# A change to a kernel

A Trainium2 kernel in raw Bass. Each change is traced through the code before it is run; then its result is given, and at the end why.

## The inputs

From the reference program:

~~~python
D_MODEL = 1024
BATCH = 1
SEQ = 1024
DEPTH = 2
DEC_BATCH = 8
DEC_SEQ = 4
PAST_LEN = 8192
PAGE_SIZE = 128
MIX_WIDTH = D_MODEL
MLA_DIM = MIX_WIDTH // 2
RWKV_DIM = MIX_WIDTH // 4
CONV_DIM = MIX_WIDTH - MLA_DIM - RWKV_DIM
MLA_HEADS = 8
MLA_V_DIM = MLA_DIM // MLA_HEADS
MLA_NOPE_DIM = 64
MLA_ROPE_DIM = 32
MLA_Q_RANK = 192
MLA_KV_RANK = 128
ROPE_THETA = 10000.0
ATTN_SCALE = (MLA_NOPE_DIM + MLA_ROPE_DIM) ** -0.5
Q_BLOCK = 128
RWKV_HEAD_DIM = 64
RWKV_HEADS = RWKV_DIM // RWKV_HEAD_DIM
DECAY_LORA = 64
ICLR_LORA = 64
GATE_LORA = 128
GN_EPS = 64e-5
CONV_WIDTH = 3
MLA_PROJ = MLA_Q_RANK + MLA_KV_RANK + MLA_ROPE_DIM
RWKV_PROJ = 3 * RWKV_DIM + DECAY_LORA + ICLR_LORA + GATE_LORA
CONV_PROJ = 3 * CONV_DIM
IN_COLS = MLA_PROJ + RWKV_PROJ + CONV_PROJ
N_GROUPS = 4
EXPERTS_PER_GROUP = 8
N_EXPERTS = N_GROUPS * EXPERTS_PER_GROUP
TOP_K = 2
EXPERT_FF = 256
MOE_BLOCK = 128
ALPHA = (2 * DEPTH) ** 0.25
BETA = (8 * DEPTH) ** -0.25
LN_EPS = 1e-5
RMS_EPS = 1e-6
~~~

The reference program's inputs, by name, type and shape:

~~~text
x_prompt: float32 [1, 1024, 1024]
x_sample: float32 [8, 4, 1024]
cache_ckv: float32 [2, 640, 128, 128]
cache_krope: float32 [2, 640, 128, 32]
state_wkv: float32 [2, 8, 4, 64, 64]
state_shift: float32 [2, 8, 1024]
state_conv: float32 [2, 8, 2, 256]
page_table: int32 [8, 64]
ln_in_g: float32 [1024]
ln_in_b: float32 [1024]
w_in: float32 [2, 1024, 2144]
g_qn: float32 [2, 192]
w_uq: float32 [2, 192, 8, 96]
g_kvn: float32 [2, 128]
w_uk: float32 [2, 128, 8, 64]
w_uv: float32 [2, 128, 8, 64]
mu_shift: float32 [2, 1024]
w0: float32 [2, 256]
w_decay: float32 [2, 64, 256]
a0: float32 [2, 256]
w_iclr: float32 [2, 64, 256]
w_gate_out: float32 [2, 128, 256]
k_k: float32 [2, 256]
k_a: float32 [2, 256]
r_k: float32 [2, 4, 64]
lnx_g: float32 [2, 256]
lnx_b: float32 [2, 256]
conv_w: float32 [2, 3, 256]
w_out: float32 [2, 1024, 1024]
ln1_g: float32 [2, 1024]
ln1_b: float32 [2, 1024]
w_group_router: float32 [2, 1024, 4]
b_group_router: float32 [2, 4]
w_expert_router: float32 [2, 1024, 32]
b_expert_router: float32 [2, 32]
w_exp_gate: float32 [2, 32, 1024, 256]
w_exp_up: float32 [2, 32, 1024, 256]
w_exp_down: float32 [2, 32, 256, 1024]
ln2_g: float32 [2, 1024]
ln2_b: float32 [2, 1024]
~~~

## The kernel

This version passes the check below. Parts that the changes do not touch are left out, as marked.

~~~python
from contextlib import ExitStack
import math
import numpy as np
import concourse.bass as bass
from concourse import mybir
F32 = mybir.dt.float32
I32 = mybir.dt.int32
ACT = mybir.ActivationFunctionType
ALU = mybir.AluOpType
AX = mybir.AxisListType
ds = bass.ds
L, D, P = 2, 1024, 128
SEQ, NB, NT = 1024, 8, 4
NPT = SEQ // P
TILES = NPT + 1
WS = NB * NT
# ... lines 17 to 27 left out
NE, FF, BLK = 32, 256, 64
NBLK = -(-TOK * 2 // BLK) - 1 + NE
NPAIR = NBLK // 2
CAP = NBLK * BLK
A_SLOTS, B_SLOTS = 2, 4
SLOT, SLOT0 = 6144, 0
SKIP = L * NE * P
# ... lines 35 to 46 left out
C_HSEL = C_EYE + 64
C_SEL4 = C_HSEL + 2
C_NEWM = C_SEL4 + 32
C_ROWM = C_NEWM + NB * WS
C_REV = C_ROWM + NB
C_VALID = C_REV + NE
C_PMOD = C_VALID + TILES
C_MH = C_PMOD + 1
C_OWNA, C_OWNB, C_PREVB = (C_MH + 1 + NPAIR * k for k in range(3))
# ... lines 56 to 62 stand in the diff
Q_END = Q_TOK + 2 * TILES
def routing_constants():
    c = np.zeros((P, Q_END), np.float32)
    c[:, Q_COL:Q_COL + P] = np.arange(P) - P
# ... lines 67 to 75 left out
def constants():
    c = np.zeros((P, C_END), np.float32)
# ... lines 78 to 93 left out
    c[:, C_SEL4:C_SEL4 + 32] = r % 32 == np.arange(32)
# ... lines 95 to 101 left out
    c[:, C_REV:C_REV + NE] = NE - np.arange(NE)
# ... lines 103 to 106 left out
    pair = np.arange(NPAIR)
    c[:, C_OWNA:C_OWNA + NPAIR] = SLOT0 + SLOT * (pair % A_SLOTS)
    c[:, C_OWNB:C_OWNB + NPAIR] = SLOT0 + SLOT * (A_SLOTS + pair % B_SLOTS)
    c[:, C_PREVB:C_PREVB + NPAIR] = SLOT0 + SLOT * (A_SLOTS + (pair - 1) % B_SLOTS)
# ... lines 111 to 116 stand in the diff
    freq = (np.float32(10000.0) ** (-np.arange(16, dtype=np.float32) / np.float32(16))).astype(np.float32)
    ang = (pos[:, None] * freq).astype(np.float32).astype(np.float64)
    t = np.zeros((TILES * P, 64), np.float32)
    t[:TOK, 0:16] = t[:TOK, 16:32] = np.cos(ang)
    t[:TOK, 32:48] = -np.sin(ang)
    t[:TOK, 48:64] = np.sin(ang)
    return t.reshape(TILES, P, 64)
# ... lines 124 to 128 left out
        self.sem, self.count, self.made = sem, {}, 0
    def plan(self, stage, steps):
        for s in steps:
            assert (stage, s) not in self.count, (stage, s)
            self.count[stage, s] = len(self.count) + 1
    def at(self, stage, step):
        return self.count[stage, step]
    def mark(self, stage, step):
        self.made += 1
        assert self.count[stage, step] == self.made, (stage, step, self.count[stage, step], self.made)
        return 1
# ... lines 140 to 163 left out
def plan(T):
    heads = range(NH)
    T["dve"].plan("init", ["zero", "idx"])
    for l in range(L + 1):
# ... lines 168 to 223 left out
        for n in range(TILES):
            T["pe"].plan(("out", l, n), ["q0"])
            if n:
                T["pe"].plan(("lg", l, n - 1), ["xT"])
# ... lines 228 to 230 left out
            T["act"].plan(("out", l, n), ["xT", "lg"])
            T["dve"].plan(("out", l, n), ["h0"])
            if n == TILES - 1:
                T["dve"].plan(("route", l), ["E6"])
            T["dve"].plan(("out", l, n), ["h1", "v", "x"])
            T["pool"].plan(("out", l, n), ["rstd"])
        T["pe"].plan(("lg", l, NPT), ["xT", "lg"])
# ... lines 238 to 252 stand in the diff
def build(nc, a, o, scratch):
    with ExitStack() as ctx:
        def sem(name):
            return ctx.enter_context(nc.semaphore(name))
        T = {n: Track(sem(n + "_done")) for n in "pe act dve pool pe_a act_a dve_a pool_a pe_b act_b dve_b pe_s act_s dve_s".split()}
        plan(T)
        pe_m, act_m, dve_m, pool_m, pe_a, act_a, dve_a, pool_a, pe_b, act_b, dve_b, pe_s, act_s, dve_s = T.values()
        three, four = range(3), range(4)
# ... lines 261 to 264 left out
        pd_out, pm_out = [sem(f"pd_out{u}") for u in four], [sem(f"pm_out{u}") for u in range(2)]
        xs_in, cv_in, row_in, rows_out, st_out = (sem(n) for n in ("xs_in", "cv_in", "row_in", "rows_out", "st_out"))
        mixA_out, mixS_out, mixC_out = sem("mixA_out"), sem("mixS_out"), sem("mixC_out")
        ckv_in, kr_in = [sem(f"ckv_in{u}") for u in four], [sem(f"kr_in{u}") for u in range(2)]
        rcst_in, w_out_s, ln1_in, mixT_in, hx_in, x_out = sem("rcst_in"), sem("w_out_s"), sem("ln1_in"), [sem(f"mixT_in{u}") for u in three], [sem(f"hx_in{u}") for u in three], sem("x_out")
        xb_in, yb_out = [sem("xb_in0"), sem("xb_in1")], sem("yb_out")
        guA_in, dnA_in = ([sem(f"{n}A_in{u}") for u in range(A_SLOTS)] for n in ("gu", "dn"))
        guB_in, dnB_in = ([sem(f"{n}B_in{u}") for u in range(B_SLOTS)] for n in ("gu", "dn"))
        def sb(name, shape, dt=F32, scope=ctx):
            return scope.enter_context(nc.sbuf_tensor(name, shape, dt))
        cst = sb("cst", [P, C_END])
        ident, ones = cst[:, C_ID:C_ID + P], cst[:, C_ONES:C_ONES + P]
# ... lines 277 to 279 left out
        gates, m8, den, rden, negm = sb("gates", [P, 2, TILES]), sb("m8", [P, 8]), sb("den", [P, 8]), sb("rden", [P, 8]), sb("negm", [P, 8])
        gn, ss, bon = sb("gn", [P, 16]), sb("ss", [P, 4]), sb("bon", [P, 4])
        smax, snmx, sneg, sden, sdn = sb("smax", [P, 8]), sb("snmx", [32, 8]), sb("sneg", [P, 8]), sb("sden", [P, 8]), sb("sdn", [32, 8])
# ... lines 283 to 289 stand in the diff
        with ExitStack() as s:
            c_a, c_b, c_x, c_h = ([sb(f"c_{n}{u}", [P, D], scope=s) for u in three] for n in "abxh")
            lnr = sb("lnr", [P, 2 * D], scope=s)
            w_in = sb("w_in", [P, 8, COLS], scope=s)
            hTg, hTs = [sb(f"hT{g}", [P, 8, 512], scope=s) for g in range(2)], sb("hTs", [P, 8, WS], scope=s)
# ... lines 295 to 318 left out
        with ExitStack() as s:
            w_out = sb("w_out", [P, 8, D], scope=s)
            o_mixT, o_h = ([sb(f"o_{n}{u}", [P, D], scope=s) for u in three] for n in ("mixT", "h"))
            o_x, o_xT, lnr1 = sb("o_x", [P, D], scope=s), sb("o_xT", [P, D], scope=s), sb("lnr1", [P, 2 * D], scope=s)
            wr, lg = sb("wr", [P, 8, 36], scope=s), sb("lg", [P, TILES, 36], scope=s)
            r_t = [sb(f"r_t{k}", [P, 288], scope=s) for k in range(12)]
            r_pos, r_cnt, r_be = sb("r_pos", [P, 6 * TILES], scope=s), sb("r_cnt", [P, NE, NCB], scope=s), sb("r_be", [64, 64], scope=s)
# ... lines 326 to 335 stand in the diff
        X = [grams[:, 512 * k:512 * k + 512].rearrange("p (h t) -> p h t", h=4) for k in range(10)]
        gD, gDT, gX, gXT, gN, gM, gB, gK, gR, gRT = X
        wukT = grams[0:64, 0:8 * KR]
# ... lines 339 to 356 left out
        ps = ctx.enter_context(nc.psum_tensor("ps", [P, 4096], F32))
        pA, pB, pC, pD = (ps[:, 1024 * k:1024 * k + 1024] for k in range(4))
        bank = [ps[:, 512 * k:512 * k + 512] for k in range(8)]
        K, Q = bank[:4], bank[4:]
# ... lines 361 to 363 left out
        def bc(t, shape):
            return t.unsqueeze(len(shape) - 1).to_broadcast(shape)
# ... lines 366 to 375 left out
        xd, mixd, ybd, pd, pm = (scratch[n] for n in ("xd", "mixd", "ybd", "pd", "pm"))
        block = ctx.enter_context(nc.Block())
        @block.sync
        def _(sp):
# ... lines 380 to 391 left out
            def load_state(l):
                for dst, src in ((vec[:], "vec"), (shp[:].rearrange("p f t -> p (f t)"), "shp"), (cvs[:], "cvs")):
                    sp.dma_start(dst, a[src][l]).then_inc(state_in, 16)
                sp.dma_start(rows[:], a["rows"][l:l + 1].to_broadcast([P, R_END])).then_inc(state_in, 16)
            def load_norm(l):
                if l:
                    sp.wait_ge(act_m.sem, act_m.at(("moe", l - 1), f"dn{NPAIR - 1}"))
                    sp.wait_ge(dve_m.sem, dve_m.at(("moe", l - 1), f"yb{NPAIR - 1}"))
                    sp.wait_ge(yb_out, 16 * NPAIR * l)
                gb = ("ln_in", 0) if l == 0 else ("ln2", l - 1)
                sp.dma_start(lnr[:], a[gb[0]][gb[1]:gb[1] + 1].to_broadcast([P, 2 * D])).then_inc(lnr_in, 16)
# ... lines 403 to 415 left out
            def store_rows_in(l, t):
                W = P if t < NPT else WS
                sp.wait_ge(act_m.sem, act_m.at(("proj", l), f"M{t}"))
# ... lines 419 to 454 left out
            def begin_output(l):
# ... lines 456 to 464 left out
                for k in range(1, 7):
                    sp.dma_start(w_out[:, k, :], a["w_out"][l][:, D * k:D * k + D]).then_inc(w_out_s, 16)
# ... lines 467 to 474 left out
            sp.dma_start(cst[:], a["cst"]).then_inc(consts_in, 16)
            sp.dma_start(flat(pidx), a["pidx"]).then_inc(consts_in, 16)
            for l in range(L):
# ... lines 478 to 518 left out
                for k in (0, 7):
                    sp.dma_start(w_out[:, k, :], a["w_out"][l][:, D * k:D * k + D]).then_inc(w_out_s, 16)
                sp.wait_ge(mixC_out, 16 * TILES * (l + 1))
                sp.wait_ge(pe_b.sem, pe_b.at(("satt", l, NB - 1), "v2"))
                sp.dma_start(lnr1[:], a["ln1"][l:l + 1].to_broadcast([P, 2 * D])).then_inc(ln1_in, 16)
# ... lines 524 to 542 left out
                sp.wait_ge(dve_m.sem, dve_m.at(("route", l), "rows"))
                if l + 1 < L:
                    sp.wait_ge(act_m.sem, act_m.at(("moe", l), "dn8"))
# ... lines 546 to 554 left out
        def _(pool):
            def rsqrt(x, shape):
                mh = cst[:shape[0], C_MH:C_MH + 1]
                return pool.tensor_tensor(x, x, mh.to_broadcast(shape), ALU.pow)
# ... lines 559 to 576 left out
            def pages(l, b, g):
                u = g
                pool.indirect_dma_start(flat(ckvr[u]), None, a["cache_ckv"],
                                        bass.IndirectOffsetOnAxis(ap=pidx[:, l, 4 * b + g:4 * b + g + 1], axis=0)).then_inc(ckv_in[u], 16)
            def ropes(l, b, g):
                pool.indirect_dma_start(krr[g % 2][:], None, a["cache_kr"],
                                        bass.IndirectOffsetOnAxis(ap=pidx[:, l, 4 * b + g:4 * b + g + 1], axis=0)).then_inc(kr_in[g % 2], 16)
# ... lines 584 to 596 left out
                ropes(l, b, 2)
                pool.wait_ge(pe_b.sem, pe_b.at(k, "k4"))
                ropes(l, b, 3)
            def rows_in(l, p):
# ... lines 601 to 611 stand in the diff
                    return
                if p >= B_SLOTS:
                    pool.wait_ge(pe_m.sem, pe_m.at(("moe", l), f"gu{p - B_SLOTS + 1}"))
                fetch(wB[p % B_SLOTS][:, 0:4096], w_gu, rowB, p, guB_in[p % B_SLOTS])
            def guA(l, p):
                if p >= NPAIR:
                    return
                if p >= A_SLOTS:
                    pool.wait_ge(pe_m.sem, pe_m.at(("moe", l), f"gu{p - A_SLOTS}"))
                fetch(wA[p % A_SLOTS][:, 0:4096], w_gu, rowA, p, guA_in[p % A_SLOTS])
            def dnB(l, p):
                if p >= NPAIR:
                    return
                if p >= B_SLOTS:
                    pool.wait_ge(pe_m.sem, pe_m.at(("moe", l), f"dn{p - B_SLOTS + 1}"))
                fetch(wB[p % B_SLOTS][:, 4096:SLOT], w_dn, rowB, p, dnB_in[p % B_SLOTS])
            def dnA(l, p):
                if p >= NPAIR:
                    return
                if p >= A_SLOTS:
                    pool.wait_ge(pe_m.sem, pe_m.at(("moe", l), f"dn{p - A_SLOTS}"))
                fetch(wA[p % A_SLOTS][:, 4096:SLOT], w_dn, rowA, p, dnA_in[p % A_SLOTS])
            def gather(l, t):
                if t >= 3:
                    pool.wait_ge(dve_m.sem, dve_m.at(("norm", l, t - 3), "v"))
                for k, c in enumerate((c_a, c_b)):
                    pool.indirect_dma_start(c[t % 3][:], None, ybd[:], bass.IndirectOffsetOnAxis(ap=dga[:, TILES * k + t:TILES * k + t + 1], axis=0)).then_inc(ya_in[t % 3], 16)
            for t in range(TILES):
                ln_root(("norm", 0, t))
            for l in range(L):
# ... lines 642 to 657 left out
                pool.wait_ge(dve_m.sem, dve_m.at(("route", l), "rows"))
                guB(l, 0)
                guA(l, 0)
                pool.wait_ge(dve_m.sem, dve_m.at(("route", l), "ids"))
# ... lines 662 to 690 left out
        def _(pe):
            def tr(out, in_, w=P):
                s = w if isinstance(w, slice) else slice(0, w)
                return pe.transpose(out, in_, ident[s, s])
            def mm(out, lhsT, rhs, start, stop):
                return pe.matmul(out, lhsT, rhs, start=start, stop=stop, skip_group_check=True)
            def transposed_rows(l, t):
                W = P if t < NPT else WS
                pe.wait_ge(dve_m.sem, dve_m.at(("norm", l, t), "x"))
                if t >= 2:
                    pe.wait_ge(act_m.sem, act_m.at(("proj", l), f"h{t - 2}"))
                elif l:
                    pe.wait_ge(act_m.sem, act_m.at(("moe", l - 1), f"dn{NPAIR - 1}"))
# ... lines 704 to 707 left out
            def feature(l, g, f):
# ... lines 709 to 713 left out
                if f == 0:
                    pe.wait_ge(act_m.sem, act_m.at(("proj", l), f"h{4 * g + 3}"))
# ... lines 716 to 720 left out
            def latent_rows(l, t):
                if t >= 2:
                    pe.wait_ge(act_m.sem, act_m.at(("proj", l), f"M{t - 2}"))
                elif l:
                    pe.wait_ge(dve_m.sem, dve_m.at(("moe", l - 1), f"yb{NPAIR - 1}"))
# ... lines 726 to 732 left out
            def sample_features(l):
                pe.wait_ge(act_m.sem, act_m.at(("proj", l), "h8"))
                pe.wait_ge(act_m.sem, act_m.at(("proj", l), f"F1.{NF - 2}"))
# ... lines 736 to 740 left out
            def sample_features_T(l):
                pe.wait_ge(act_m.sem, act_m.at(("proj", l), "Ft"))
# ... lines 743 to 772 left out
            class Tile:
# ... lines 774 to 905 left out
                def sq(self, r):
# ... lines 907 to 912 left out
                    x, xT = (gD, gDT) if r % 2 == 0 else (gX, gXT)
# ... lines 914 to 916 left out
                def rr(self, r):
# ... lines 918 to 921 left out
                    x, xT = (gX, gXT) if r % 2 == 0 else (gD, gDT)
# ... lines 923 to 1293 left out
            class Output:
# ... lines 1295 to 1318 left out
                def turned(self, n):
                    l = self.l
                    pe.wait_ge(dve_m.sem, dve_m.at(("out", l, n), "x"))
                    if n:
                        pe.wait_ge(act_m.sem, act_m.at(("out", l, n - 1), "lg"))
                    else:
                        pe.wait_ge(act_s.sem, act_s.at(("sfin", l), "a"))
                    for k in range(8):
                        m = tr(K23[:, k * P:k * P + P], o_x[:, k * P:k * P + P])
                    m.then_inc(pe_m.sem, pe_m.mark(("lg", l, n), "xT"))
                def logits(self, n):
                    l = self.l
                    pe.wait_ge(act_m.sem, act_m.at(("out", l, n), "xT"))
# ... lines 1332 to 1336 left out
            def last_slot(l, t):
# ... lines 1338 to 1345 left out
                tr(K[3][0:8, 0:P], smax[:])
                done(tr(K[3][0:8, P:2 * P], sden[:]), "m")
                out.products(4)
                for h in range(NH):
# ... lines 1350 to 1363 left out
                    if h == 0:
                        pe.wait_ge(dve_s.sem, dve_s.at(k, "w"))
                        done(tr(K[3][:, 256:264], sfd[:, 0:P], 8), "wT")
# ... lines 1367 to 1374 left out
                pe.wait_ge(dve_m.sem, dve_m.at(("route", l), "E6"))
                mm(rank[:, 0:7 * NE], cst[:, C_LT:C_LT + P], chosen[:, 0:7 * NE], True, False)
                mm(rank[:, NE:7 * NE], ones, before[:, NE:7 * NE], False, True)
                out.turned(TILES - 1)
                out.logits(TILES - 1)
                pe.wait_ge(dve_m.sem, dve_m.at(("route", l), "E7"))
                mm(rank[:, 8 * NE:9 * NE], cst[:, C_LT:C_LT + P], chosen[:, 8 * NE:9 * NE], True, False)
                mm(rank[:, 8 * NE:9 * NE], ones, before[:, 8 * NE:9 * NE], False, True)
                mm(rank[:, 7 * NE:8 * NE], ones, before[:, 7 * NE:8 * NE], True, False)
                mm(Q[1][:, 64:64 + NE], ones, before[:, 7 * NE:8 * NE], True, False)
                pe.wait_ge(dve_m.sem, dve_m.at(("route", l), "E8"))
                mm(rank[:, 7 * NE:8 * NE], cst[:, C_LT:C_LT + P], chosen[:, 7 * NE:8 * NE], False, True)
                mm(Q[1][:, 64:64 + NE], ones, chosen[:, 7 * NE:8 * NE], False, True).then_inc(pe_m.sem, pe_m.mark(("route", l), "rank"))
                pe.wait_ge(dve_m.sem, dve_m.at(("route", l), "diag"))
                mm(Q[1][:, 0:64], ones[0:64], r_be[:], True, True).then_inc(pe_m.sem, pe_m.mark(("route", l), "be"))
                for c in range(2 * TILES):
                    g = 32 * (c % 4)
                    if c in (0, 8):
                        pe.wait_ge(dve_m.sem, dve_m.at(("route", l), f"oh{c // 8}"))
# ... lines 1394 to 1420 stand in the diff
                    for c in range(2):
                        m = tr(pC[:, c * P:c * P + P], hid[:, c * P:c * P + P])
                    m.then_inc(pe_m.sem, pe_m.mark(k, f"hT{p}"))
                def dn(p, at):
                    pe.wait_ge(act_m.sem, act_m.at(k, f"hT{p}"))
                    if p:
                        pe.wait_ge(act_m.sem, act_m.at(k, f"dn{p - 1}"))
                        pe.wait_ge(dve_m.sem, dve_m.at(k, f"yb{p - 1}"))
                    pe.wait_ge(dnB_in[p % B_SLOTS], 16 * (l * (NPAIR // B_SLOTS) + p // B_SLOTS + 1))
                    pe.wait_ge(dnA_in[p % A_SLOTS], 16 * (l * (NPAIR // A_SLOTS) + p // A_SLOTS + 1))
                    for q in range(2):
                        for c in range(2):
                            w = 4096 + 1024 * c + 512 * q
# ... lines 1434 to 1443 stand in the diff
                    if p + 1 < NPAIR:
                        at = slot_of(p + 1)
# ... lines 1446 to 1453 stand in the diff
                project(l)
                sample_tile(l)
                first_slot(l)
# ... lines 1457 to 1461 left out
        def _(act):
            def cp(out, in_):
                return act.activation(out, in_, ACT.Copy)
            def load_x(l, t):
                src = a["x"] if l == 0 else xd
# ... lines 1467 to 1469 left out
            def scaled(l, t):
                act.wait_ge(x_in[t % 3], 16 * (l * 3 + t // 3 + 1))
                act.activation(c_x[t % 3][:], c_x[t % 3][:], ACT.Copy, scale=ALPHA).then_inc(act_m.sem, act_m.mark(("norm", l, t), "ax"))
# ... lines 1473 to 1477 left out
            def transposed_rows(l, t):
# ... lines 1479 to 1484 left out
                m.then_inc(act_m.sem, act_m.mark(("proj", l), f"h{t}"))
            def conv_feature(l, g, f):
# ... lines 1487 to 1489 left out
                cp(stage[n % 4][:], bank[4 + n % 2]).then_inc(act_m.sem, act_m.mark(("proj", l), f"F{g}.{f}"))
            def latent_rows(l, t):
# ... lines 1492 to 1494 left out
                cp(mst[t % 2][:W], bank[6 + t % 2][:W, 0:MLA]).then_inc(act_m.sem, act_m.mark(("proj", l), f"M{t}"))
            def sample_features(l):
                act.wait_ge(pe_m.sem, pe_m.at(("proj", l), "Ft"))
                act.wait_ge(zero_out, 48)
                for j in four:
                    n = min(512, (NF - 4 * j) * P)
                    m = cp(stage[4][32 * j:32 * j + 32, 0:n], bank[4][32 * j:32 * j + 32, 0:n])
                m.then_inc(act_m.sem, act_m.mark(("proj", l), "Ft"))
            def sample_features_T(l):
# ... lines 1504 to 1509 left out
                cp(cvss[:, 4:6], v3(bank[3], 2, WS)).then_inc(act_m.sem, act_m.mark(("proj", l), "Fs"))
# ... lines 1511 to 1843 left out
            class Output:
                def __init__(self, l):
                    self.l, self.at = l, 0
                def turned(self, n):
                    l, i = self.l, OUT_ORDER[n]
                    act.wait_ge(dve_m.sem, dve_m.at(("out", l, n), "x"))
                    act.dma_start(xd[i * P:i * P + P], o_x[:]).then_inc(x_out, 16)
                    act.wait_ge(pe_m.sem, pe_m.at(("lg", l, n), "xT"))
                    cp(o_xT[:], K23).then_inc(act_m.sem, act_m.mark(("out", l, n), "xT"))
                def logits(self, n):
                    l, i = self.l, OUT_ORDER[n]
                    act.wait_ge(pe_m.sem, pe_m.at(("lg", l, n), "lg"))
                    cp(lg[:, i, :], K[2][:, 0:36]).then_inc(act_m.sem, act_m.mark(("out", l, n), "lg"))
# ... lines 1857 to 1885 left out
            def output(l):
                k = ("route", l)
                act.wait_ge(dve_m.sem, dve_m.at(k, "E8"))
                act.activation(r_g[:, 0:36], r_g[:, 0:36], ACT.Exp).then_inc(act_m.sem, act_m.mark(k, "e1"))
# ... lines 1890 to 1898 stand in the diff
                def hT(p):
                    act.wait_ge(pe_m.sem, pe_m.at(k, f"hT{p}"))
                    cp(hidT[:], pC[:, 0:256]).then_inc(act_m.sem, act_m.mark(k, f"hT{p}"))
                def dn(p):
                    act.wait_ge(pe_m.sem, pe_m.at(k, f"dn{p}"))
                    act.wait_ge(yb_out, 16 * (l * NPAIR + p))
                    cp(yb[:, 512:1024], pD[:, 512:1024]).then_inc(act_m.sem, act_m.mark(k, f"dn{p}"))
                def store(p):
# ... lines 1907 to 1915 stand in the diff
                    hT(p)
                    if p:
# ... lines 1918 to 1925 stand in the diff
                    load_x(l + 1, t)
            for t in three:
                load_x(0, t)
# ... lines 1929 to 1944 left out
        def _(dve):
# ... lines 1946 to 1955 left out
            def normalized(stage, x, out, g):
                u = stage[2] % 2
                dve.wait_ge(pool_m.sem, pool_m.at(stage, "rstd"))
                dve.scalar_tensor_tensor(out[:], x[:], lnt[:, u, 0:1], g[:, 0:D], ALU.subtract, ALU.mult)
                dve.drain()
                dve.scalar_tensor_tensor(out[:], out[:], lnt[:, u, 2:3], g[:, D:2 * D], ALU.mult, ALU.add)\
# ... lines 1962 to 1970 left out
            def norm_v(l, t):
# ... lines 1972 to 1974 left out
                else:
                    dve.wait_ge(ya_in[u], 32 * (3 * (l - 1) + t // 3 + 1))
                    dve.wait_ge(act_m.sem, act_m.at(("norm", l, t), "ax"))
# ... lines 1978 to 1999 left out
            def sample_features(l):
                dve.wait_ge(act_m.sem, act_m.at(("proj", l), "Fs"))
# ... lines 2002 to 2486 left out
            def choose(l, m, n, step=None):
# ... lines 2488 to 2506 left out
                dve.wait_ge(act_m.sem, act_m.at(("out", l, n - 1), "lg"))
# ... lines 2508 to 2538 left out
                if step:
                    done.then_inc(dve_m.sem, dve_m.mark(("route", l), step))
            class Output:
# ... lines 2542 to 2551 left out
                def norm(self, n):
# ... lines 2553 to 2558 left out
                    if n:
                        dve.wait_ge(pe_m.sem, pe_m.at(("lg", l, n - 1), "xT"))
# ... lines 2561 to 2615 left out
            def route(l):
                k_ = ("route", l)
                total = Q[1][:, 64:64 + NE]
                nb, end, first_row = (r_t[10][:, NE * k:NE * k + NE] for k in range(3))
                ended, blk = r_t[8][0:64, 0:NE], r_t[8][0:64, NE:NE + 1]
# ... lines 2621 to 2623 left out
                dve.wait_ge(pe_m.sem, pe_m.at(k_, "rank"))
                tt(r_cnt[:], bc(total, [P, NE, NCB]), rcst[:, Q_BLK:Q_BLK + NCB].unsqueeze(1).to_broadcast([P, NE, NCB]), ALU.is_gt)
# ... lines 2626 to 2628 left out
                dve.tensor_tensor_scan(end, ones[:, 0:NE], nb, 0.0, ALU.mult, ALU.add)
                dve.drain()
                tt(first_row, end, nb, ALU.subtract)
                dve.tensor_scalar(ended, end[0:64], cst[0:64, C_ROW:C_ROW + 1], None, ALU.is_le)
# ... lines 2633 to 2637 left out
                tt(dst, Q[0][:, 0:TILES * NE].rearrange("p (i e) -> p i e", i=TILES), first_row.unsqueeze(1).to_broadcast([P, TILES, NE]), ALU.add)
                dve.tensor_scalar(r_be[:], ident[0:64, 0:64], blk, None, ALU.mult).then_inc(dve_m.sem, dve_m.mark(k_, "diag"))
                dve.drain()
                spots = r_e[:].rearrange("p k (i e) -> p k i e", e=NE)
                tt(spots, spots, dst.unsqueeze(1).to_broadcast([P, 2, TILES, NE]), ALU.mult)
                dve.drain()
                pos, page, col = (r_pos[:, 2 * TILES * k:2 * TILES * k + 2 * TILES] for k in range(3))
                dve.tensor_reduce(pos, r_e[:].rearrange("p k (i e) -> p (k i) e", e=NE), AX.X, ALU.add)
                dve.wait_ge(pe_m.sem, pe_m.at(k_, "be"))
# ... lines 2647 to 2651 left out
                tt(r_page[:], bc(pos, [P, 2 * TILES, NPAIR + 1]), rcst[:, Q_PAIR:Q_PAIR + NPAIR + 1].unsqueeze(1).to_broadcast([P, 2 * TILES, NPAIR + 1]), ALU.is_ge)
# ... lines 2653 to 2655 left out
                dve.tensor_scalar(t_b, eB, float(NE), float(SKIP), ALU.is_ge, ALU.mult)
                dve.scalar_tensor_tensor(t_a, eB, float(P), erow[:].to_broadcast([P, NPAIR]), ALU.mult, ALU.add)
# ... lines 2658 to 2661 left out
                dve.scalar_tensor_tensor(t_c, eA, float(P), erow[:].to_broadcast([P, NPAIR]), ALU.mult, ALU.add)
                dve.drain()
                tt(sameP, own, sameB, ALU.subtract)
                dve.scalar_tensor_tensor(rowA[:], own, float(SKIP), t_c, ALU.mult, ALU.add).then_inc(dve_m.sem, dve_m.mark(k_, "rows"))
# ... lines 2666 to 2669 left out
                for k, (c, e) in enumerate(((0, 8), (8, 2 * TILES))):
                    tt(r_col[:, c:e, :], bc(col[:, c:e], [P, e - c, P]), rcst[:, Q_COL:Q_COL + P].unsqueeze(1).to_broadcast([P, e - c, P]), ALU.is_equal)\
                        .then_inc(dve_m.sem, dve_m.mark(k_, f"oh{k}"))
                dve.tensor_copy(dga[:], pos)
                dve.tensor_scalar(erow[:], erow[:], float(NE * P), None, ALU.add)
                g4 = r_g[:, 0:36].rearrange("p (i g) -> p i g", g=4)
                s0, s1, s2, s3, s4 = (r_g[:, 36 + 9 * k:45 + 9 * k] for k in range(5))
                dve.wait_ge(act_m.sem, act_m.at(k_, "e2"))
# ... lines 2678 to 2681 left out
                dve.drain()
                dve.reciprocal(s2, s0)
                dve.drain()
                tt(gates[:, 0, :], s2, cst[:, C_VALID:C_VALID + TILES], ALU.mult)
# ... lines 2686 to 2692 stand in the diff
                tt(sameB, sameB, cst[:, C_OWNB:C_OWNB + NPAIR], ALU.mult)
                tt(sameP, sameP, cst[:, C_PREVB:C_PREVB + NPAIR], ALU.mult)
                dve.drain()
                tt(own, own, sameB, ALU.add)
# ... lines 2697 to 2703 stand in the diff
                    dve.wait_ge(act_m.sem, act_m.at(k, f"gu{p}"))
                    dve.scalar_tensor_tensor(gt[:], gt[:], 1.0, pB[:, 0:256], ALU.add, ALU.mult)
                    dve.drain()
                    dve.scalar_tensor_tensor(hid[:], gt[:], 0.5, pB[:, 256:512], ALU.mult, ALU.mult).then_inc(dve_m.sem, dve_m.mark(k, step))
                def rows_of(p):
# ... lines 2709 to 2720 stand in the diff
            flat_idx = flat(pidx)
            dve.tensor_scalar(flat_idx, flat_idx, 8.0, None, ALU.mult)
            dve.tensor_copy(erow[:], cst[:, C_ROW:C_ROW + 1])
            dve.drain()
            dve.tensor_scalar(flat_idx, flat_idx, cst[:, C_PMOD:C_PMOD + 1], None, ALU.add).then_inc(dve_m.sem, dve_m.mark("init", "idx"))
            for l in range(L):
# ... lines 2727 to 2732 left out
                route(l)
# ... lines 2734 to 2736 left out
def feature_major(v, f):
    return np.moveaxis(v.reshape(v.shape[:-1] + (f, P)), -1, 0)
def layout(I):
    g = {k: np.asarray(v) for k, v in I.items()}
    A = {}
    x = np.zeros((TILES * P, D), np.float32)
    x[:SEQ], x[SEQ:TOK] = g["x_prompt"][0], g["x_sample"].reshape(WS, D)
    A["x"] = x
    def kmajor(w):
        l, d, n = w.shape
        return w.reshape(l, d // P, P, n).transpose(0, 2, 1, 3).reshape(l, P, -1)
    A["w_in"] = kmajor(g["w_in"])
    A["w_out"] = kmajor(g["w_out"])
    A["wr"] = kmajor(np.concatenate([g["w_group_router"], g["w_expert_router"]], -1))
    uq = g["w_uq"]
    rope = np.zeros((L, 2 * P, 256), np.float32)
    rope[:, :QR] = uq[..., 64:].reshape(L, QR, 256)
    A["wuqr"] = kmajor(rope)
    nope = np.zeros((L, 2 * P, 512), np.float32)
    nope[:, :QR] = uq[..., :64].reshape(L, QR, 512)
    A["wuqn"] = kmajor(nope)
    A["wuk"] = g["w_uk"].reshape(L, KR, 512)
    A["wukT"] = g["w_uk"].transpose(0, 3, 2, 1).reshape(L, 64, NH * KR)
    A["wuv"] = g["w_uv"].reshape(L, KR, 512)
    A["wlora"] = np.concatenate([g["w_decay"], g["w_iclr"]], 1)
    A["wgate"] = g["w_gate_out"]
    parts = [feature_major(g[n].reshape(L, -1), k) for n, k in
             (("mu_shift", 8), ("w0", 2), ("a0", 2), ("k_k", 2), ("k_a", 2), ("r_k", 2))]
    parts += [feature_major(g["conv_w"].reshape(L, 3, 256), 2).reshape(P, L, 6)]
    A["vec"] = np.concatenate(parts, -1).transpose(1, 0, 2)
    A["rows"] = np.concatenate([g[n].reshape(L, -1) for n in ("g_qn", "g_kvn", "lnx_g", "lnx_b", "b_group_router", "b_expert_router")], -1)
    A["ln_in"] = np.concatenate([g["ln_in_g"], g["ln_in_b"]])[None]
    A["ln1"] = np.concatenate([g["ln1_g"], g["ln1_b"]], -1)
    A["ln2"] = np.concatenate([g["ln2_g"], g["ln2_b"]], -1)
    sh = np.zeros((L, P, 8, NB, NT), np.float32)
    sh[..., 0] = g["state_shift"].reshape(L, NB, 8, P).transpose(0, 3, 2, 1)
    A["shp"] = sh.reshape(L, P, -1)
    cv = np.zeros((L, P, 2, NB, 6), np.float32)
# ... lines 2775 to 2781 stand in the diff
    A["cache_kr"] = g["cache_krope"].reshape(L * POOL * 8, KP * RR)
    pages = np.repeat(g["page_table"].reshape(NB * 4, 16), 8, axis=1).T
    A["pidx"] = np.concatenate([pages + l * POOL for l in range(L)], 1)
    A["rcst"] = routing_constants()
    A["cst"], A["window"], A["cs"] = constants(), causal_window(), rope_tables()
    return {k: np.ascontiguousarray(v) for k, v in A.items()}
OUTS = {"y": (TILES * P, D), "ckv": (L * TOK, KR), "kr": (L * TOK, RR), "wkv_p": (L, P, 128), "sh_p": (L, P, 8), "cv_p": (L, P, 2, 2),
        "sh_s": (L, P, 256), "wkv_s": (L, P, 1024), "cv_s": (L, P, 96)}
def kernel(**inputs):
# ... lines 2791 to 2796 left out
    scratch = {n: nc.dram_tensor(n, s, t).ap() for n, s, t in
               (("xd", (TILES * P, D), F32), ("mixd", (TILES, P, D), F32), ("ybd", (CAP, D), F32),
# ... lines 2799 to 2803 left out
    ckv, kr = R["ckv"].reshape(L, TOK, KR), R["kr"].reshape(L, TOK, RR)
    def heads(s):
        s = s.reshape(s.shape[:-3] + (2, 64) + s.shape[-2:])
        s = np.moveaxis(s, (-4, -3, -2, -1), (-3, -1, -4, -2))
        return s.reshape(s.shape[:-4] + (4, 64, 64))
    wkv_p = heads(R["wkv_p"].reshape(L, 1, P, 2, 64))
    wkv_s = heads(R["wkv_s"].reshape(L, P, NB, 2, 64).transpose(0, 2, 1, 3, 4))
    sh_p = R["sh_p"].transpose(0, 2, 1).reshape(L, 1, RW)
    sh_s = R["sh_s"].reshape(L, P, 8, NB, NT)[..., 0].transpose(0, 3, 2, 1).reshape(L, NB, RW)
    cv_p = R["cv_p"].transpose(0, 3, 2, 1).reshape(L, 1, 2, 256)
    cv_s = R["cv_s"].reshape(L, P, 2, NB, 6)[..., 4:6].transpose(0, 3, 4, 2, 1).reshape(L, NB, 2, 256)
    out = (y[:SEQ].reshape(1, SEQ, D), y[SEQ:TOK].reshape(NB, NT, D),
           ckv[:, :SEQ].reshape(L, NPT, P, KR), kr[:, :SEQ].reshape(L, NPT, P, RR), wkv_p, sh_p, cv_p,
           ckv[:, SEQ:].reshape(L, NB, NT, KR), kr[:, SEQ:].reshape(L, NB, NT, RR), wkv_s, sh_s, cv_s)
    return tuple(np.ascontiguousarray(v) for v in out)
~~~

## The check

Each version is built for the chip and then run in the instruction-level simulator with its race detector on. The run must end, and the outputs must be finite and agree with the reference within bounds. A version can fail by a data race, a semaphore race, a deadlock, NaN or inf, wrong values, a read of memory that it has not written, or a refusal by the build. The simulator fills memory that was never written with NaN and refuses most reads of bytes that still belong to an earlier tile.

## Change 1, to the kernel above

~~~diff
--- before.py
+++ after.py
@@ -56,7 +56,8 @@
 C_ROW = C_PREVB + NPAIR
 C_SEG = C_ROW + 1
 C_SEG4 = C_SEG + 2 * P
-C_END = C_SEG4 + WS
+C_QUAD = C_SEG4 + WS
+C_END = C_QUAD + 1
 Q_COL, Q_PAIR, Q_BLK = 0, P, P + NPAIR + 1
 NCB = -(-TOK // BLK)
 Q_TOK = Q_BLK + NCB
@@ -111,6 +112,7 @@
     c[:, C_ROW] = i
     c[:, C_SEG:C_SEG + 2 * P] = np.arange(2 * P) % CH != 0
     c[:, C_SEG4:C_SEG4 + WS] = np.arange(WS) % NT != 0
+    c[:, C_QUAD] = i // 32
     return c
 def rope_tables():
     pos = np.concatenate([np.arange(SEQ), 8192 + np.arange(WS) % NT]).astype(np.float32)
@@ -238,15 +240,13 @@
         T["pe"].plan(("route", l), ["rank", "be", "part", "ids"])
         T["act"].plan(("route", l), ["e1", "e2"])
         T["dve"].plan(("route", l), ["E7", "E8", "diag", "rows", "oh0", "oh1", "part", "ids"])
-        T["pe"].plan(("moe", l), ["xT0", "gu0", "xT1"])
-        T["act"].plan(("moe", l), ["xT0", "gu0", "xT1"])
-        T["dve"].plan(("moe", l), ["hid0"])
+        T["pe"].plan(("moe", l), ["gu0"])
+        T["act"].plan(("moe", l), ["gu0"])
+        T["dve"].plan(("moe", l), ["xT0", "xT1", "hid0", "xT2"])
         for p in range(NPAIR):
-            T["pe"].plan(("moe", l), ([f"dn{p - 1}"] if p else []) + [f"hT{p}"] + ([f"gu{p + 1}"] if p + 1 < NPAIR else []) +
-                         ([f"xT{p + 2}"] if p + 2 < NPAIR else []))
-            T["act"].plan(("moe", l), ([f"dn{p - 1}"] if p else []) + [f"hT{p}"] + ([f"gu{p + 1}"] if p + 1 < NPAIR else []) +
-                          ([f"xT{p + 2}"] if p + 2 < NPAIR else []))
-            T["dve"].plan(("moe", l), ([f"yb{p - 1}"] if p else []) + ([f"hid{p + 1}"] if p + 1 < NPAIR else []))
+            T["pe"].plan(("moe", l), ([f"dn{p - 1}"] if p else []) + [f"hT{p}"] + ([f"gu{p + 1}"] if p + 1 < NPAIR else []))
+            T["act"].plan(("moe", l), ([f"dn{p - 1}"] if p else []) + [f"hT{p}"] + ([f"gu{p + 1}"] if p + 1 < NPAIR else []))
+            T["dve"].plan(("moe", l), ([f"yb{p - 1}"] if p else []) + ([f"hid{p + 1}"] if p + 1 < NPAIR else []) + ([f"xT{p + 3}"] if p + 3 < NPAIR else []))
         T["pe"].plan(("moe", l), [f"dn{NPAIR - 1}"])
         T["act"].plan(("moe", l), [f"dn{NPAIR - 1}"])
         T["dve"].plan(("moe", l), [f"yb{NPAIR - 1}"])
@@ -283,7 +283,7 @@
         smg = sb("smg", [P, 4])
         pidx = sb("pidx", [P, 2, 32], I32)
         dga = sb("dga", [P, 2 * TILES], I32)
-        idall = sb("idall", [P, NPAIR], I32)
+        idall = sb("idall", [P, 4 * NPAIR], I32)
         rowA, rowB, offA = sb("rowA", [P, NPAIR], I32), sb("rowB", [P, NPAIR], I32), sb("offA", [1, NPAIR], I32)
         erow = sb("erow", [P, 1])
         bns, lnt = sb("bns", [P, 2, 12]), sb("lnt", [P, 2, 4])
@@ -326,10 +326,10 @@
             r_page, r_col = sb("r_page", [P, 2 * TILES, NPAIR + 1], scope=s), sb("r_col", [P, 2 * TILES, P], scope=s)
             r_own, rcst = sb("r_own", [P, 2 * TILES, NPAIR], scope=s), sb("rcst", [P, Q_END], scope=s)
             r_e, r_sum = sb("r_e", [P, 2, TILES * NE], scope=s), sb("r_sum", [P, TILES, NE], scope=s)
-            r_part, r_g = sb("r_part", [P, P], scope=s), sb("r_g", [P, 36 + 5 * TILES], scope=s)
+            r_part, r_g = sb("r_part", [P, 4 * P], scope=s), sb("r_g", [P, 36 + 5 * TILES], scope=s)
         with ExitStack() as s:
             xb = [sb(f"xb{k}", [P, D], scope=s) for k in range(2)]
-            xbT, yb = sb("xbT", [P, D], scope=s), sb("yb", [P, D], scope=s)
+            xbT, yb = [sb(f"xbT{k}", [P, D], scope=s) for k in range(2)], sb("yb", [P, D], scope=s)
             gt, hid, hidT = (sb(n, [P, 256], scope=s) for n in ("gt", "hid", "hidT"))
             w_slots = sb("w_slots", [P, (A_SLOTS + B_SLOTS) * SLOT], scope=s)
         wA, wB = ([w_slots[:, SLOT * k:SLOT * k + SLOT] for k in r] for r in (range(A_SLOTS), range(A_SLOTS, A_SLOTS + B_SLOTS)))
@@ -601,11 +601,13 @@
                 if p >= NPAIR:
                     return
                 if p >= 2:
-                    pool.wait_ge(pe_m.sem, pe_m.at(("moe", l), f"xT{p - 2}"))
-                pool.indirect_dma_start(xb[p % 2][:], None, xd[:], bass.IndirectOffsetOnAxis(ap=idall[:, p:p + 1], axis=0)).then_inc(xb_in[p % 2], 16)
+                    pool.wait_ge(dve_m.sem, dve_m.at(("moe", l), f"xT{p - 2}"))
+                for q in four:
+                    pool.indirect_dma_start(xb[p % 2][:, 256 * q:256 * q + 256], None, x_quarters, bass.IndirectOffsetOnAxis(ap=idall[:, 32 * q + p:32 * q + p + 1], axis=0)).then_inc(xb_in[p % 2], 16)
             def fetch(dst, src, row, p, in_):
                 pool.indirect_dma_start(dst, None, src, bass.IndirectOffsetOnAxis(ap=row[:, p:p + 1], axis=0),
                                         bounds_check=SKIP - 1, oob_is_err=False).then_inc(in_, 16)
+            x_quarters = xd.rearrange("t (r c) -> (t r) c", r=4)
             w_gu, w_dn = (a[w].rearrange("e p n -> (e p) n") for w in ("w_gu", "w_dn"))
             def guB(l, p):
                 if p >= NPAIR:
@@ -1394,27 +1396,21 @@
                     m = mm(Q[2][g:g + 32, 0:P], r_own[:, c, :], r_col[:, c, :], c < 4, c >= 2 * TILES - 4)
                 m.then_inc(pe_m.sem, pe_m.mark(("route", l), "part"))
                 pe.wait_ge(dve_m.sem, dve_m.at(("route", l), "part"))
-                mm(Q[3][:, 0:NPAIR], r_part[:], cst[:, C_SEL4:C_SEL4 + 32], True, True).then_inc(pe_m.sem, pe_m.mark(("route", l), "ids"))
+                for q in four:
+                    m = mm(Q[3][:, 32 * q:32 * q + NPAIR], r_part[:, P * q:P * q + P], cst[:, C_SEL4:C_SEL4 + 32], True, True)
+                m.then_inc(pe_m.sem, pe_m.mark(("route", l), "ids"))
             def experts(l):
                 k = ("moe", l)
-                def xT(p):
-                    pe.wait_ge(xb_in[p % 2], 16 * (l * (NPAIR // 2) + p // 2 + 1))
-                    if p:
-                        pe.wait_ge(act_m.sem, act_m.at(k, f"xT{p - 1}"))
-                    else:
-                        pe.wait_ge(dve_m.sem, dve_m.at(("route", l), "ids"))
-                    for c in range(8):
-                        m = tr(pA[:, c * P:c * P + P], xb[p % 2][:, c * P:c * P + P])
-                    m.then_inc(pe_m.sem, pe_m.mark(k, f"xT{p}"))
                 def slot_of(p):
                     return pe.value_load(offA[0:1, p:p + 1], min_val=0, max_val=(A_SLOTS + B_SLOTS - 1) * SLOT)
                 def gu(p, at):
-                    pe.wait_ge(act_m.sem, act_m.at(k, f"xT{p}"))
+                    pe.wait_ge(dve_m.sem, dve_m.at(k, f"xT{p}"))
                     pe.wait_ge(guB_in[p % B_SLOTS], 16 * (l * (NPAIR // B_SLOTS) + p // B_SLOTS + 1))
                     pe.wait_ge(guA_in[p % A_SLOTS], 16 * (l * (NPAIR // A_SLOTS) + p // A_SLOTS + 1))
+                    x = xbT[p % 2]
                     for c in range(8):
-                        mm(pB[64:128, 0:512], xbT[:, c * P + 64:c * P + P], wB[p % B_SLOTS][:, 512 * c:512 * c + 512], c == 0, c == 7)
-                        m = mm(pB[0:64, 0:512], xbT[:, c * P:c * P + 64], w_slots[:, ds(at + 512 * c, 512)], c == 0, c == 7)
+                        mm(pB[64:128, 0:512], x[:, c * P + 64:c * P + P], wB[p % B_SLOTS][:, 512 * c:512 * c + 512], c == 0, c == 7)
+                        m = mm(pB[0:64, 0:512], x[:, c * P:c * P + 64], w_slots[:, ds(at + 512 * c, 512)], c == 0, c == 7)
                     m.then_inc(pe_m.sem, pe_m.mark(k, f"gu{p}"))
                 def hT(p):
                     pe.wait_ge(dve_m.sem, dve_m.at(k, f"hid{p}"))
@@ -1434,10 +1430,9 @@
                             mm(pD[64:128, 512 * q:512 * q + 512], hidT[:, c * P + 64:c * P + P], wB[p % B_SLOTS][:, w:w + 512], c == 0, c == 1)
                             m = mm(pD[0:64, 512 * q:512 * q + 512], hidT[:, c * P:c * P + 64], w_slots[:, ds(at + w, 512)], c == 0, c == 1)
                     m.then_inc(pe_m.sem, pe_m.mark(k, f"dn{p}"))
-                xT(0)
+                pe.wait_ge(dve_m.sem, dve_m.at(("route", l), "ids"))
                 at = slot_of(0)
                 gu(0, at)
-                xT(1)
                 for p in range(NPAIR):
                     if p:
                         dn(p - 1, slot_of(p - 1))
@@ -1446,8 +1441,6 @@
                     hT(p)
                     if p + 1 < NPAIR:
                         gu(p + 1, at)
-                    if p + 2 < NPAIR:
-                        xT(p + 2)
                 dn(NPAIR - 1, slot_of(NPAIR - 1))
             pe.wait_ge(consts_in, 32)
             for l in range(L):
@@ -1890,9 +1883,6 @@
                 act.activation(r_g[:, 72:81], r_g[:, 72:81], ACT.Exp).then_inc(act_m.sem, act_m.mark(k, "e2"))
             def experts(l):
                 k = ("moe", l)
-                def xT(p):
-                    act.wait_ge(pe_m.sem, pe_m.at(k, f"xT{p}"))
-                    cp(xbT[:], pA).then_inc(act_m.sem, act_m.mark(k, f"xT{p}"))
                 def gu(p):
                     act.wait_ge(pe_m.sem, pe_m.at(k, f"gu{p}"))
                     act.activation(gt[:], pB[:, 0:256], ACT.Tanh, scale=0.5).then_inc(act_m.sem, act_m.mark(k, f"gu{p}"))
@@ -1907,9 +1897,7 @@
                     act.wait_ge(dve_m.sem, dve_m.at(k, f"yb{p}"))
                     act.wait_ge(act_m.sem, act_m.at(k, f"dn{p}"))
                     act.dma_start(ybd[p * P:p * P + P], yb[:]).then_inc(yb_out, 16)
-                xT(0)
                 gu(0)
-                xT(1)
                 for p in range(NPAIR):
                     if p:
                         dn(p - 1)
@@ -1918,8 +1906,6 @@
                         store(p - 1)
                     if p + 1 < NPAIR:
                         gu(p + 1)
-                    if p + 2 < NPAIR:
-                        xT(p + 2)
                 dn(NPAIR - 1)
                 store(NPAIR - 1)
                 for t in three:
@@ -2686,7 +2672,7 @@
                 dve.drain()
                 tt(gates[:, 1, :], gates[:, 0, :], s4, ALU.mult)
                 dve.wait_ge(pe_m.sem, pe_m.at(k_, "part"))
-                dve.tensor_copy(r_part[:], Q[2][:, 0:P]).then_inc(dve_m.sem, dve_m.mark(k_, "part"))
+                dve.tensor_copy(r_part[:].rearrange("p (q r t) -> p q r t", q=4, r=4), Q[2][:, 0:P].rearrange("p (q t) -> p q t", q=4).unsqueeze(2).to_broadcast([P, 4, 4, 32])).then_inc(dve_m.sem, dve_m.mark(k_, "part"))
                 dve.tensor_scalar(own, own, -1.0, 1.0, ALU.mult, ALU.add)
                 dve.drain()
                 tt(own, own, cst[:, C_OWNA:C_OWNA + NPAIR], ALU.mult)
@@ -2697,7 +2683,7 @@
                 dve.drain()
                 tt(offA[:], own[0:1], sameP[0:1], ALU.add)
                 dve.wait_ge(pe_m.sem, pe_m.at(k_, "ids"))
-                dve.tensor_copy(idall[:], Q[3][:, 0:NPAIR]).then_inc(dve_m.sem, dve_m.mark(k_, "ids"))
+                dve.tensor_scalar(idall[:], Q[3][:, 0:4 * NPAIR], 4.0, cst[:, C_QUAD:C_QUAD + 1], ALU.mult, ALU.add).then_inc(dve_m.sem, dve_m.mark(k_, "ids"))
             def experts(l):
                 k = ("moe", l)
                 def hidden(p, step):
@@ -2709,12 +2695,22 @@
                     dve.wait_ge(pe_m.sem, pe_m.at(k, f"dn{p}"))
                     dve.wait_ge(yb_out, 16 * (l * NPAIR + p))
                     dve.tensor_copy(yb[:, 0:512], pD[:, 0:512]).then_inc(dve_m.sem, dve_m.mark(k, f"yb{p}"))
+                def xT(p):
+                    dve.wait_ge(xb_in[p % 2], 64 * (l * (NPAIR // 2) + p // 2 + 1))
+                    if p >= 2:
+                        dve.wait_ge(pe_m.sem, pe_m.at(k, f"gu{p - 2}"))
+                    dve.transpose(xbT[p % 2][:].rearrange("p (c i t) -> p i c t", c=8, i=4), xb[p % 2][:].rearrange("p (i c t) -> p i c t", c=8, i=4)).then_inc(dve_m.sem, dve_m.mark(k, f"xT{p}"))
+                xT(0)
+                xT(1)
                 hidden(0, "hid0")
+                xT(2)
                 for p in range(NPAIR):
                     if p:
                         rows_of(p - 1)
                     if p + 1 < NPAIR:
                         hidden(p + 1, f"hid{p + 1}")
+                    if p + 3 < NPAIR:
+                        xT(p + 3)
                 rows_of(NPAIR - 1)
             dve.memset(stage[4][:], 0.0).then_inc(dve_m.sem, dve_m.mark("init", "zero"))
             dve.wait_ge(consts_in, 32)
@@ -2775,7 +2771,7 @@
     cv[..., 0:2] = g["state_conv"].reshape(L, NB, 2, 2, P).transpose(0, 4, 3, 1, 2)
     A["cvs"] = cv.reshape(L, P, -1)
     A["stS"] = g["state_wkv"].reshape(L, NB, 2, 2, 64, 64).transpose(0, 3, 5, 1, 2, 4).reshape(L, P, -1)
-    A["w_gu"] = np.concatenate([w.reshape(L * NE, 8, P, FF).transpose(0, 2, 1, 3) for w in
+    A["w_gu"] = np.concatenate([w.reshape(L * NE, 4, 8, 32, FF).transpose(0, 1, 3, 2, 4).reshape(L * NE, P, 8, FF) for w in
                                 (g["w_exp_gate"], g["w_exp_up"])], -1).reshape(L * NE, P, 4096)
     A["w_dn"] = g["w_exp_down"].reshape(L * NE, 2, P, D).transpose(0, 2, 1, 3).reshape(L * NE, P, 2048)
     A["cache_ckv"] = g["cache_ckv"].reshape(L * POOL * 8, KP * KR)
~~~

### Trace

1. Hunks in order.
- Constants: `C_QUAD`, one column of `cst`, holds `i // 32`.
- Plans: PE and ACT lose the moe `xT*` steps; DVE gains `xT0, xT1, hid0, xT2`, then `yb, hid, xT{p+3}`.
- `idall` becomes 4*NPAIR wide, `r_part` 4*P wide, `xbT` two tiles.
- Pool: `rows_in` issues four quarter-row gathers from `x_quarters` and waits on DVE.
- PE: four `ids` matmuls into Q[3]; `xT` goes; `gu` reads `xbT[p % 2]`.
- ACT: the `xT` copies go.
- DVE: broadcast `r_part` copy, `idall` by `tensor_scalar`, new `xT` by `dve.transpose`.
- Host: `w_gu` rows are permuted.

2. Sizes. TOK is 1056, so NBLK = 33 - 1 + 32 = 64, NPAIR = 32, TILES = 9, NCB = 17. `idall` has 128 columns and Q[3] is read over 0:128, all written by q = 0..3 at 32q. Each of those matmuls has start and stop True on disjoint columns of one bank. Clearing the written bits harms nothing, because no group stays open.

3. Are the indices right? `r_part[k, 128q + 32r + t] = part[k, 32q + t]`. The matmul gives row m = 32r + t, column 32q + p: the id of token 32q + t in pair p. Times 4 plus m // 32 gives 4*id + r. The view `"t (r c) -> (t r) c"` makes that row x[id, 256r : 256r+256]. So `xb[32r+t, 256q+j] = x[tok 32q+t, 256r+j]`. Correct.

4. Does the transpose match the weights? The input is read as (i c t), so block (i, c) starts at 256i + 32c; the output block starts at 128c + 32i. The Trainium skill's Vector page says that the DVE transposes independent 32x32 blocks, which suits this. Result: `xbT[32r+t', 128c+32i+t] = x[tok 32i+t, 256r+32c+t']`. On the host, `reshape(L*NE, 4, 8, 32, FF)` with `transpose(0, 1, 3, 2, 4)` puts feature 256r+32c+t' on partition 32r+t', chunk c. They agree for both gate and up. Both views have shape [128, 4, 8, 32] in SBUF fp32.

5. Semaphore values. Four DMAs of 16 make 64 per pair. `64 * (l * 16 + p // 2 + 1)`: l=0, p=0 waits 64; p=2 waits 128; p=31 waits 1024; l=1, p=31 waits 2048. The next pair of the same parity is issued only after `xT{p - 2}`, which had waited for the full count. No partial count can be mistaken.

6. Reuse of `xbT`. `xT(p)` waits PE `gu{p-2}`, the last reader of that parity; PE `gu` waits DVE `xT{p}`. At p = 0, 1 the previous readers are in the previous layer, which this layer's route waits follow. `slot_of(0)` reads `offA`; the moved wait on route `ids` comes directly before it and `offA` is written earlier on DVE.

7. Marks on DVE: xT0, xT1, hid0, xT2; p=0: hid1, xT3; p=1: yb0, hid2, xT4; p=28: yb27, hid29, xT31; p=29: yb28, hid30; p=31: yb30; then yb31. The plan gives the same order.

8. Can DVE block the ring? At `xT(p+3)` DVE holds back `yb{p}`, so PE stops at `dn(p+1)`. Pool must therefore issue `rows_in(p+3)` before `dnA(p+3)`, which waits `dn{p+1}`. The old PE stopped at `xT(p+2)` before `dn(p)`, and so needed `rows_in(p+2)` before `dnA(p+2)`. Shifted by one, the demand is identical, likewise for dnB and guA. Pool's loop is left out, but its working old order meets the new demand.

9. Placement in SBUF. The input, output and expert scopes are each closed before the next opens, so their tiles share addresses. Bytes per partition from a common base, output scope: `w_out` to 32768, `o_mixT`/`o_h` to 57344, `o_x`, `o_xT`, `lnr1` to 73728, `wr` to 74880, `lg` to 76176, then twelve `r_t` of 1152 from 76192 to 90016. Thus r_t[8] starts at 85408, r_t[9] at 86560, r_t[10] at 87712, r_t[11] at 88864. `r_pos` begins at 90016.

10. Expert scope before: xb 8192, xbT 4096, yb 4096, three small tiles 3072, so `w_slots` at 19456. After: one more 4096, so 23552. wB[0] is the third slot: before 19456 + 2*24576 = 68608, now 72704. `guB(l, 0)` writes `wB[0][:, 0:4096]`, 16384 bytes: before 68608 to 84992, now 72704 to 89088.

11. What is live then? Pool issues `guB(l, 0)` after only `dve_m.at(("route", l), "rows")`. The old write ended 416 bytes below r_t[8]. The new one covers r_t[8], r_t[9], r_t[10] and 224 bytes of r_t[11]. After the `rows` mark DVE still runs `dve.tensor_scalar(own, own, -1.0, 1.0, ...)`, `tt(own, own, sameB, ALU.add)` and `tt(offA[:], own[0:1], sameP[0:1], ALU.add)`. Nothing orders these with the weight gather.

12. Where are `own`, `sameB`, `sameP`? Their definition is left out. The old version raced nowhere, so they lie outside 68608..84992 and cannot be in r_t[1] to r_t[7] wholly under it. The route temporaries that are printed, `ended`/`blk` in r_t[8] and `nb`/`end`/`first_row` in r_t[10], sit exactly in the band just above the old boundary, now written. The printed lines show the protected band lost, but not the last link; the later tiles (r_cnt and beyond) stay clear.

13. Other overlays. `guA(l, 0)` now writes 23552 to 39936, over `w_out` and `o_mixT`, idle by then. `r_col`, `r_own`, `r_part` and `r_g` lie above 95024, beyond the first guB write. The scope's end moves from 166912 to 171008; the SBUF total cannot be formed from what is printed. The next layer's `load_norm` waits on `dn31`.

14. Weighing. Arithmetic, layouts, counts and ring order close. The weak place is the 4096-byte move of `w_slots`, which pushes the early weight gather over r_t[8..11] while the route on DVE continues after `rows`. The forecast is a data race between the `guB(l, 0)` gather and the route's pair temporaries, held with moderate confidence because their tile is not printed.

Verdict before the run: it fails with a data race (chance of passing: 43 in 100).

### Result

The version passed the check. It also gave the right result on a Trainium2 chip.

## Why change 1 passed

A near version read memory that it had not written, or went out of bounds:

~~~text
RuntimeError: Attempt to read data for sbuf tensor offA (id: 35) accessed memory that's uninitialized
~~~

From that version to this one:

~~~diff
--- before.py
+++ after.py
@@ -1431,4 +1431,5 @@
                             m = mm(pD[0:64, 512 * q:512 * q + 512], hidT[:, c * P:c * P + 64], w_slots[:, ds(at + w, 512)], c == 0, c == 1)
                     m.then_inc(pe_m.sem, pe_m.mark(k, f"dn{p}"))
+                pe.wait_ge(dve_m.sem, dve_m.at(("route", l), "ids"))
                 at = slot_of(0)
                 gu(0, at)
~~~

The easiest place to break was the first read of `offA` on PE. The old `xT(p)` on PE held the `else` branch `pe.wait_ge(dve_m.sem, dve_m.at(("route", l), "ids"))`, and `xT(0)` ran before `at = slot_of(0)`. The change deletes that function. `slot_of(0)` is a `pe.value_load(offA[0:1, p:p+1], ...)`, and it runs before `gu(0, at)`, so the wait on DVE `xT0` inside `gu` comes too late to protect it.

The added `pe.wait_ge(dve_m.sem, dve_m.at(("route", l), "ids"))` directly before `slot_of(0)` restores the order. On DVE, `tt(offA[:], own[0:1], sameP[0:1], ALU.add)` precedes the `idall` operation that marks `ids`.

The near version differs by that one line. Its run stopped at a read of `sbuf tensor offA` that was "uninitialized": PE loaded the slot offset before DVE had written it.

The rule comes from the code and the message, and agrees with the architecture page: engines run independently and only a semaphore orders them. The layout also holds: the 32x32 block transpose puts feature 256r+32c+t on partition 32r+t, chunk c, as the permuted `w_gu` does. The chip run was right too.

The trace in hindsight. The forecast was wrong. Steps 10 to 12 computed that `wB[0]` moves from 68608 to 72704 and that the first `guB` write then covers `r_t[8]` to `r_t[10]` and part of `r_t[11]`. They then treated the printed tenants of that band, `ended`/`blk` and `nb`/`end`/`first_row`, as a sign of danger, and assumed without evidence that `own`, `sameB` or `sameP` lay there.

The printed lines show no late use of the named tenants, though lines between them are left out. The last printed use of `blk` is in the `r_be` operation marked `diag`, and that of `first_row` is in the `dst` addition; both come before the `rows` mark, on which Pool waits ahead of `guB(l, 0)`. Step 12 also misplaced the old boundary: `r_t[7]` runs from 84256 to 85408, so it was not wholly inside the old write, which ended at 84992. Its last 416 bytes are newly covered too, and step 11 left them out; `r_t[0]`, from 76192, was wholly inside and is missing from step 12. Of the operands printed after that mark, `pos` and `col` are in `r_pos`, from 90016, above 89088. The run with the race detector reported no race on the remaining pair tiles.

Step 6 had the real risk and closed it with the right line, but gave it one sentence and no weight in step 14. Step 8 left Pool's order as presumed; the passing run met no deadlock.

To carry over. When a removed block carried a wait for a register load as well as for its own data, check that the wait now stands before that load. When a resized tile shifts an overlay, compare the last use of each covered tile with the mark that releases the writer before calling it a race.
